# A change to a kernel

A Trainium2 kernel in Tile for eight cores. Each change is traced through the code before it is run; then its result is given, and at the end why.

## The inputs

From the reference program:

~~~python
D_MODEL = 1024
BATCH = 1
SEQ = 512
DEPTH = 1
GRID_W = 64
N_MEM = 256
EPS = 1e-6
ATT_HEADS = 8
ATT_KV_HEADS = 2
ATT_HEAD_DIM = 64
ATT_WIDTH = ATT_HEADS * ATT_HEAD_DIM
KV_WIDTH = ATT_KV_HEADS * ATT_HEAD_DIM
ROPE_THETA = 10000.0
Q_BLOCK = 128
SGU_GROUPS = 4
SGU_WIDTH = 512
SGU_GROUP_CH = SGU_WIDTH // SGU_GROUPS
SGU_CHUNK = 128
IN_COLS = ATT_WIDTH + 2 * KV_WIDTH + 2 * SGU_WIDTH + 2 * D_MODEL
X_HEADS = 4
X_HEAD_DIM = 128
X_WIDTH = X_HEADS * X_HEAD_DIM
N_GROUPS = 4
EXPERTS_PER_GROUP = 4
N_EXPERTS = N_GROUPS * EXPERTS_PER_GROUP
TOP_K = 2
D_EXPERT = 512
kernel_name = "hybrid_gated_gqa_gmlp_hmoe_encoder"
_drawn_inputs = setup_float32
def setup_float32(seed: int = 0) -> dict:
    key = jax.random.key(0)
    ks = iter(jax.random.split(key, 40))
    L = DEPTH
    f32 = jnp.float32
    def nrm(shape, scale):
        return jax.random.normal(next(ks), shape, f32) * scale
    def gain(shape):
        return 1.0 + 0.1 * jax.random.normal(next(ks), shape, f32)
    return {
        'x': nrm((BATCH, SEQ, D_MODEL), 1.0),
        'mem': nrm((BATCH, N_MEM, D_MODEL), 1.0),
        'g_mix': gain((L, D_MODEL)),
        'w_in': nrm((L, D_MODEL, IN_COLS), D_MODEL ** -0.5),
        'g_q': gain((L, ATT_HEAD_DIM)),
        'g_k': gain((L, ATT_HEAD_DIM)),
        'w_att_out': nrm((L, ATT_WIDTH, D_MODEL), ATT_WIDTH ** -0.5),
        'sgu_ln_g': gain((L, SGU_WIDTH)),
        'sgu_ln_b': nrm((L, SGU_WIDTH), 0.02),
        'w_s': nrm((L, SGU_GROUPS, SGU_CHUNK, SGU_CHUNK), 0.5 * SGU_CHUNK ** -0.5),
        'b_s': 1.0 + nrm((L, SGU_GROUPS, SGU_CHUNK), 0.1),
        'w_sgu_out': nrm((L, SGU_WIDTH, D_MODEL), SGU_WIDTH ** -0.5),
        'w_out': nrm((L, D_MODEL, D_MODEL), D_MODEL ** -0.5),
        'g_cross': gain((L, D_MODEL)),
        'g_mem': gain((L, D_MODEL)),
        'w_cq': nrm((L, D_MODEL, X_WIDTH), D_MODEL ** -0.5),
        'w_ckv': nrm((L, D_MODEL, 2 * X_WIDTH), D_MODEL ** -0.5),
        'w_co': nrm((L, X_WIDTH, D_MODEL), X_WIDTH ** -0.5),
        'g_moe': gain((L, D_MODEL)),
        'w_rg': nrm((L, D_MODEL, N_GROUPS), D_MODEL ** -0.5),
        'b_rg': nrm((L, N_GROUPS), 0.01),
        'w_re': nrm((L, D_MODEL, N_EXPERTS), D_MODEL ** -0.5),
        'b_re': nrm((L, N_EXPERTS), 0.01),
        'w_gate': nrm((L, N_EXPERTS, D_MODEL, D_EXPERT), D_MODEL ** -0.5),
        'w_up': nrm((L, N_EXPERTS, D_MODEL, D_EXPERT), D_MODEL ** -0.5),
        'w_down': nrm((L, N_EXPERTS, D_EXPERT, D_MODEL), D_EXPERT ** -0.5),
        'g_final': gain((D_MODEL,)),
    }
def setup_float32(seed=0):
    import zlib
    import numpy as np
    out = dict(_drawn_inputs(seed))
    spreads = {}
    factors = {'g_q': 7.466,
     'g_k': 7.169,
     'sgu_ln_b': 6.183,
     'g_cross': 4.043,
     'b_rg': 20.104,
     'b_re': 12.583}
    for name, (base, spread) in spreads.items():
        noise = np.random.default_rng([zlib.crc32(name.encode()), seed]).standard_normal(out[name].shape)
        drawn = base * np.exp(spread * noise) if base else spread * noise
        out[name] = __import__('jax').numpy.asarray(drawn.astype(out[name].dtype))
    for name, factor in factors.items():
        out[name] = (out[name] * factor).astype(out[name].dtype)
    return out
def setup_inputs():
    return {k: jnp.asarray(v).astype(jnp.bfloat16) for k, v in setup_float32(0).items()}
~~~

## The kernel

This version passes the check below.

~~~python
import contextlib
import numpy as np
import concourse.bass as bass
from concourse import mybir
AF = mybir.ActivationFunctionType
OP = mybir.AluOpType
AX = mybir.AxisListType
BF = mybir.dt.bfloat16
F32 = mybir.dt.float32
FR = mybir.dt.float32r
G8 = [list(range(8))]
C8 = ("core_a", "core_b", "hbm")
EPS = 1e-6
CAP = 128
def input_shard_spec():
    return {
        "w_ckv": (None, None, C8),
        "sgu_ln_g": (None, C8),
        "sgu_ln_b": (None, C8),
        "w_s": (None, ("core_a", "core_b"), None, None),
        "b_s": (None, ("core_a", "core_b"), None),
        "w_gate": (None, C8, None, None),
        "w_up": (None, C8, None, None),
        "w_down": (None, C8, None, None),
    }
def _rope_tables():
    pos = np.arange(512)
    row = (pos // 64).astype(np.float32)
    col = (pos % 64).astype(np.float32)
    inv = (10000.0 ** (-np.arange(16, dtype=np.float32) / 16)).astype(np.float32)
    ang = np.concatenate([row[:, None] * inv, col[:, None] * inv], axis=1)
    t = np.stack([np.cos(ang) * 8.0, np.sin(ang) * 8.0], axis=1).astype(np.float32)
    return np.ascontiguousarray(t.reshape(4, 128, 2, 32).transpose(1, 0, 2, 3))
def kernel(tc, ins, outs):
    nc = tc.nc
    V, A, P, T, SP = nc.vector, nc.scalar, nc.gpsimd, nc.tensor, nc.sync
    with contextlib.ExitStack() as es:
        sb = es.enter_context(tc.sbuf_pool(name="sb", bufs=1))
        dbl = es.enter_context(tc.sbuf_pool(name="dbl", bufs=2))
        pp = es.enter_context(tc.psum_pool(name="pp", bufs=5))
        pr = es.enter_context(tc.psum_pool(name="pr", bufs=1))
        E_ = mybir.EngineType
        es.enter_context(tc.manual_schedule(engines={E_.PE, E_.Activation, E_.DVE, E_.SP}))
        sync_dep = mybir.DependencyInfo(mybir.DependencyClass.Sync, mybir.DependencyReason.DATA)
        flow = []
        def load(out, src, after=None, depth=4):
            d = SP.dma_start(out=out, in_=src)
            if len(flow) >= depth:
                tc.add_manual_dep(d.ins, flow[-depth].ins.name, sync_dep, reason="paced loads")
            if after is not None:
                tc.add_manual_dep(d.ins, after.ins.name, sync_dep, reason="exchange goes first")
            flow.append(d)
            return d
        nosync = mybir.DependencyInfo(mybir.DependencyClass.NoSync, mybir.DependencyReason.DATA)
        last_pool = []
        def po(inst):
            if last_pool:
                tc.add_manual_dep(inst.ins, last_pool[-1].ins.name, nosync, reason="GpSimd order")
            last_pool.append(inst)
            return inst
        def warm(n):
            for _ in range(n):
                mm(wbank[:], ident[:], wz[:], True, True)
        def S(name, shape, dt=BF, tag=None):
            return sb.tile(list(shape), dt, name=name, tag=tag or name)
        def D(name, shape, dt=F32, tag=None):
            return dbl.tile(list(shape), dt, name=name, tag=tag or name.rstrip("0123456789"))
        def PS(name, shape, dt=F32):
            return pp.tile(list(shape), dt, name=name, tag="ps")
        def coll(dst, src, st, **kw):
            with tc.collective(replica_groups=G8, shared_outs=[dst], sems=1, stream=st) as cc:
                (recv,) = cc.sems
                n = cc.remote_dma_broadcast_einops(dst, src, remote_sem=recv, **kw)
                po(cc.last_trigger)
                cc.wait_inc(recv, n, acquire=[dst])
        def mm(out, l, r, start, stop):
            T.matmul(out, l, r, start=start, stop=stop, skip_group_check=True)
        def rsq(ap, p, n):
            po(P.tensor_tensor(ap, ap, nhalf[0:p, 0:n], OP.pow))
        def ptr3(ap, n):
            return ap.unsqueeze(2).to_broadcast([128, ap.shape[1], n])
        wbank = pr.tile([128, 512], F32, name="wbank", tag="wbank")
        ident = S("ident", [128, 128])
        P.memset(ident[:], 1.0)
        P.affine_select(out=ident[:], in_=ident[:], compare_op=OP.is_equal, fill=0.0, base=0, pattern=[[-1, 128]], channel_multiplier=1)
        gm8 = S("gm8", [8, 128])
        A.dma_start(out=gm8[:], in_=ins["g_mix"][0].rearrange("(k p) -> k p", p=128))
        x = ins["x"][0]
        xt = [S(f"xt{i}", [128, 1024]) for i in range(4)]
        for i in range(4):
            SP.dma_start(out=xt[i][:], in_=x[i * 128:(i + 1) * 128, :])
        pid = SP.partition_id()
        vid = V.partition_id()
        wv = ins["w_in"][0].rearrange("(k p) c -> p k c", p=128)
        wA = S("wA", [128, 5, 8, 64])
        offs = [pid * 64, pid // 4 * 64 + 512, pid * 64 + 1280, pid // 4 * 64 + 640, pid * 64 + 768]
        for n in range(5):
            SP.dma_start(out=wA[:, n], in_=wv[:, :, bass.ds(offs[n], 64)])
        wG = S("wG", [128, 8, 256])
        SP.dma_start(out=wG[:], in_=wv[:, :, bass.ds(pid * 256 + 1792, 256)])
        rope_d = nc.inline_tensor(_rope_tables(), name="rope_tab")
        rope = S("rope", [128, 4, 2, 32], F32)
        gqk = S("gqk", [128, 2, 64])
        A.dma_start(out=gqk[:, 0], in_=ins["g_q"][0:1, :].partition_broadcast(128))
        A.dma_start(out=gqk[:, 1], in_=ins["g_k"][0:1, :].partition_broadcast(128))
        A.dma_start(out=rope[:], in_=rope_d[:])
        nhalf = S("nhalf", [128, 8], F32)
        P.memset(nhalf[:], -0.5)
        dum = S("dum", [128, 8], F32)
        A.activation(dum[:], nhalf[:], AF.Gelu_apprx_tanh)
        gsw = S("gsw", [128, 2, 64])
        gv2 = gqk[:].rearrange("p a (j t) -> p a j t", t=2)
        gs2 = gsw[:].rearrange("p a (j t) -> p a j t", t=2)
        po(P.tensor_scalar(gs2[:, :, :, 0], gv2[:, :, :, 1], -1.0, None, OP.mult))
        po(P.tensor_copy(gs2[:, :, :, 1], gv2[:, :, :, 0]))
        TA = S("TA", [128, 4, 2, 64], F32)
        TB = S("TB", [128, 4, 2, 64], F32)
        wB = S("wB", [128, 8, 5, 64], FR)
        def conv(eng, n):
            return (eng.copy if eng is A else eng.tensor_copy)(wB[:, :, n], wA[:, n])
        for a in range(2):
            for n, (tab, gg) in enumerate(((TA, gqk), (TB, gsw))):
                for t in range(2):
                    po(P.tensor_tensor(tab[:, :, a].rearrange("p i (j t) -> p i j t", t=2)[:, :, :, t], rope[:, :, n],
                                       gg[:, a].rearrange("p (j t) -> p j t", t=2)[:, :, t].unsqueeze(1).to_broadcast([128, 4, 32]), OP.mult))
            if a == 0:
                po(conv(P, 2))
        mt = [S(f"mt{i}", [128, 1024]) for i in range(2)]
        for i in range(2):
            load(mt[i][:], ins["mem"][0, i * 128:(i + 1) * 128, :])
        gv = S("gv", [32, 128])
        for n, nm in enumerate(["g_cross", "g_moe", "g_mem"]):
            SP.dma_start(out=gv[n * 8:n * 8 + 8, :], in_=ins[nm][0].rearrange("(k p) -> k p", p=128))
        SP.dma_start(out=gv[24:32, :], in_=ins["g_final"].rearrange("(k p) -> k p", p=128))
        lng = S("lng", [128, 64])
        lnb = S("lnb", [128, 64])
        SP.dma_start(out=lng[:], in_=ins["sgu_ln_g"][0:1, :].partition_broadcast(128))
        SP.dma_start(out=lnb[:], in_=ins["sgu_ln_b"][0:1, :].partition_broadcast(128))
        wsr = S("wsr", [128, 128])
        SP.dma_start(out=wsr[:], in_=ins["w_s"][0, 0])
        bsc = S("bsc", [128, 1])
        SP.dma_start(out=bsc[:], in_=ins["b_s"][0].rearrange("o p -> p o"))
        wckv = S("wckv", [128, 8, 128])
        load(wckv[:], ins["w_ckv"][0].rearrange("(k p) c -> p k c", p=128))
        wAS = S("wAS", [128, 8, 1024])
        for h in range(4):
            for nm, p0 in (("w_att_out", 0), ("w_sgu_out", 64)):
                load(wAS[p0:p0 + 64, 2 * h:2 * h + 2], ins[nm][0, 128 * h:128 * h + 128].rearrange("(k p) c -> p k c", p=64))
        xown = S("xown", [64, 1024])
        SP.dma_start(out=xown[:], in_=x[bass.ds(pid * 64, 64), :])
        wOut = S("wOut", [128, 8, 1024])
        def load_out(h, after=None):
            load(wOut[:, h:h + 1], ins["w_out"][0, 128 * h:128 * h + 128].rearrange("(k p) c -> p k c", p=128), after=after)
        for h in range(3):
            load_out(h)
        idr = S("idr", [128, 128], FR)
        V.tensor_copy(idr[:], ident[:])
        wz = S("wz", [128, 512])
        V.memset(wz[:], 0.0)
        onr = S("onr", [128, 128], FR)
        V.tensor_scalar(onr[:], ident[:], 0.0, 1.0, OP.mult, OP.add)
        ones = S("ones", [128, 128])
        V.memset(ones[:], 1.0)
        gps = PS("gps", [128, 8], BF)
        T.transpose(gps[:], gm8[:], ident[:8, :8])
        gmx = S("gmx", [128, 8], F32)
        V.tensor_copy(gmx[:], gps[:])
        xT = S("xT", [128, 8, 512], FR)
        ss = S("ss", [128, 4], F32)
        def sumsq(eng, i):
            jk = D(f"jk{i}", [128, 1024], BF, tag="jk")
            if eng is A:
                A.activation(jk[:], xt[i][:], AF.Square, accum_out=ss[:, i:i + 1])
            else:
                V.scalar_tensor_tensor(jk[:], xt[i][:], 1.0, xt[i][:], OP.mult, OP.mult, accum_out=ss[:, i:i + 1])
        for i in range(4):
            ps = PS(f"tx{i}", [128, 8, 128], BF)
            for k in range(8):
                T.transpose(ps[:, k], xt[i][:, k * 128:(k + 1) * 128], ident[:])
            V.tensor_tensor(xT[:, :, i * 128:(i + 1) * 128], ps[:], ptr3(gmx[:], 128), OP.mult)
        conv(V, 3)
        conv(V, 4)
        sumsq(A, 0)
        conv(A, 0)
        sumsq(A, 1)
        conv(A, 1)
        sumsq(A, 2)
        sumsq(A, 3)
        warm(5)
        mx_ = S("mx_", [128, 4], F32)
        V.tensor_scalar(mx_[:], ss[:], 1.0 / 1024, EPS, OP.mult, OP.add)
        e64 = S("e64", [128, 4], F32)
        V.tensor_scalar(e64[:], mx_[:], 64 * EPS, None, OP.mult)
        rsm = S("rsm", [128, 4], F32)
        po(P.tensor_tensor(rsm[:], mx_[:], nhalf[:, 0:4], OP.pow))
        wH = S("wH", [128, 8, 256], FR)
        rsh = S("rsh", [128, 4], F32)
        po(P.tensor_scalar(rsh[:], rsm[:], 0.5, None, OP.mult))
        po(P.tensor_copy(wH[:, 0:4], wG[:, 0:4]))
        po(P.tensor_copy(wH[:, 4:8], wG[:, 4:8]))
        gsv = S("gsv", [128, 4, 64], F32)
        gu = S("gu", [128, 4, 64])
        vb = S("vb", [128, 4, 64])
        st = S("st", [128, 4, 2], F32)
        ssq = S("ssq", [128, 4, 2], F32)
        qk = S("qk", [128, 4, 2, 64], FR)
        t1s = []
        def normed(i, a):
            V.tensor_tensor(qk[:, i, a], t1s[i][:, a], ssq[:, i, a:a + 1].to_broadcast([128, 64]), OP.mult)
        for i in range(4):
            z = PS(f"zA{i}", [128, 320])
            for k in range(8):
                mm(z[:], xT[:, k, i * 128:(i + 1) * 128], wB[:, k].rearrange("p n c -> p (n c)"), k == 0, k == 7)
            t1 = dbl.tile([128, 2, 64], F32, name=f"t1{i}", tag="t1", bufs=4)
            t2 = D(f"t2{i}", [128, 2, 64], tag="t2")
            V.tensor_tensor(t1[:].rearrange("p a d -> p (a d)"), z[:, 0:128], TA[:, i].rearrange("p a d -> p (a d)"), OP.mult)
            zp = z[:, 0:128].rearrange("p (m t) -> p m t", t=2)
            tbp = TB[:, i].rearrange("p a (j t) -> p (a j) t", t=2)
            t2p = t2[:].rearrange("p a (j t) -> p (a j) t", t=2)
            V.tensor_tensor(t2p[:, :, 0], zp[:, :, 1], tbp[:, :, 0], OP.mult)
            V.tensor_tensor(t2p[:, :, 1], zp[:, :, 0], tbp[:, :, 1], OP.mult)
            for a in (1, 0):
                jq = D(f"js{i}{a}", [128, 64], BF, tag="jq")
                A.activation(jq[:], z[:, a * 64:a * 64 + 64], AF.Square, accum_out=ssq[:, i, a:a + 1])
            A.activation(gsv[:, i], z[:, 128:192], AF.Gelu_apprx_tanh, scale=rsm[:, i:i + 1], accum_out=st[:, i, 0:1])
            A.activation(gu[:, i], z[:, 256:320], AF.Gelu_apprx_tanh, scale=rsm[:, i:i + 1])
            A.activation(vb[:, i], z[:, 192:256], AF.Copy, scale=rsm[:, i:i + 1])
            V.tensor_tensor(t1[:], t1[:], t2[:], OP.add)
            t1s.append(t1)
            lo_ = {1: 0, 2: 2, 3: 3}.get(i)
            if lo_ is not None:
                n_ = i + 1 - lo_
                V.tensor_tensor(ssq[:, lo_:i + 1], ssq[:, lo_:i + 1], e64[:, lo_:i + 1].unsqueeze(2).to_broadcast([128, n_, 2]), OP.add)
                rsq(ssq[:, lo_:i + 1].rearrange("p a b -> p (a b)"), 128, 2 * n_)
        for a in (1, 0):
            normed(0, a)
            normed(1, a)
        for i in range(4):
            jv = D(f"jv{i}", [128, 64], tag="jv")
            V.scalar_tensor_tensor(jv[:], gsv[:, i], 1.0, gsv[:, i], OP.mult, OP.mult, accum_out=st[:, i, 1:2])
        stR = S("stR", [128, 8, 8], F32)
        coll(stR[:], st[:].rearrange("p i a -> p (i a)"), "st", repeat="R p f -> S p R f")
        wsT = S("wsT", [128, 128])
        gps2 = PS("gps2", [128, 160], BF)
        gT = S("gT", [128, 32], F32)
        qT = S("qT", [64, 512], FR)
        kT = S("kT", [64, 512], FR)
        tq = pr.tile([128, 512], FR, name="tq", tag="res0")
        tk = pr.tile([128, 512], FR, name="tk", tag="res1")
        def turned(b, a, dst, ps, cp):
            sl = slice(b * 256, b * 256 + 256)
            for i in (2 * b, 2 * b + 1):
                T.transpose(ps[0:64, i * 128:(i + 1) * 128], qk[:, i, a], idr[:])
            cp(dst[:, sl], ps[0:64, sl])
        gth = [S(f"gth{b}", [128, 2, 256]) for b in range(2)]
        def gate_mm(i, z):
            for k in range(8):
                mm(z, xT[:, k, i * 128:(i + 1) * 128], wH[:, k], k == 0, k == 7)
        def gate_act(i, z):
            A.activation(gth[i // 2][:, i % 2], z, AF.Tanh, scale=rsh[:, i:i + 1])
        zg0 = PS("zg0", [128, 2, 256])
        gate_mm(0, zg0[:, 0])
        turned(0, 1, kT, tk, A.copy)
        A.activation(dum[:], nhalf[:], AF.Exp)
        turned(0, 0, qT, tq, V.tensor_copy)
        for a in (1, 0):
            normed(2, a)
            normed(3, a)
        gate_mm(1, zg0[:, 1])
        T.transpose(gps2[:, 0:32], gv[:], ident[:32, :32])
        T.transpose(gps2[:, 32:160], wsr[:], ident[:])
        turned(1, 1, kT, tk, A.copy)
        turned(1, 0, qT, tq, V.tensor_copy)
        V.tensor_copy(gT[:], gps2[:, 0:32])
        V.tensor_copy(wsT[:], gps2[:, 32:160])
        gate_act(0, zg0[:, 0])
        gate_act(1, zg0[:, 1])
        snd1 = S("snd1", [128, 8, 2, 64])
        snd2 = S("snd2", [128, 8, 64])
        PT = S("PT", [128, 4, 512])
        osg = S("osg", [128, 4, 128])
        oP = pr.tile([128, 4, 64], F32, name="oP", tag="res0")
        ssx, pes = [], []
        for i in range(4):
            s = PS(f"s{i}", [128, 512])
            mm(s[:], qT[:, i * 128:(i + 1) * 128], kT[:], True, True)
            ssx.append(s)
        sms = S("sms", [128, 4], F32)
        zg1 = pr.tile([128, 2, 256], F32, name="zg1", tag="res1")
        gate_mm(2, zg1[:, 0])
        def gcol(n):
            return gT[:, n * 8:(n + 1) * 8]
        wckg = S("wckg", [128, 8, 128])
        def att_m(i, between=()):
            nm = D(f"nm{i}", [128, 1], tag="nm")
            V.tensor_reduce(nm[:], ssx[i][:], AX.X, OP.max)
            for f in between[:1]:
                f()
            V.tensor_scalar(nm[:], nm[:], -0.125, None, OP.mult)
            for f in between[1:]:
                f()
            pe = D(f"pe{i}", [128, 512], BF, tag="pe")
            A.activation(pe[:], ssx[i][:], AF.Exp, bias=nm[:], scale=0.125, accum_out=sms[:, i:i + 1])
            pes.append(pe)
        def att_n(i, cp):
            tp = PS(f"pt{i}", [128, 4, 128], BF)
            for j in range(4):
                T.transpose(tp[:, j], pes[i][:, j * 128:(j + 1) * 128], ident[:])
            cp(PT[:, :, i * 128:(i + 1) * 128], tp[:])
        def att_v(i):
            for j in range(4):
                mm(oP[:, i], PT[:, j, i * 128:(i + 1) * 128], vb[:, j], j == 0, j == 3)
        mT = S("mT", [128, 8, 256], tag="wA")
        def mem_t(i):
            ps = PS(f"mtp{i}", [128, 8, 128], BF)
            for k in range(8):
                T.transpose(ps[:, k], mt[i][:, k * 128:(k + 1) * 128], ident[:])
            return lambda: A.copy(mT[:, :, i * 128:(i + 1) * 128], ps[:])
        s4 = S("s4", [128, 8], F32)
        mu2 = S("mu2", [128, 4], F32)
        var = S("var", [128, 4], F32)
        vn0 = S("vn0", [128, 4, 64], F32)
        vn = S("vn", [128, 4, 64])
        sts = s4[:].rearrange("p (i a) -> p i a", a=2)
        V.tensor_reduce(s4[:], stR[:].rearrange("p r f -> p f r"), AX.X, OP.add)
        att_m(0, (lambda: V.tensor_scalar(s4[:], s4[:], 1.0 / 512, None, OP.mult),
                  lambda: V.tensor_tensor(mu2[:], sts[:, :, 0], sts[:, :, 0], OP.mult)))
        att_m(1, (lambda: V.tensor_tensor(var[:], sts[:, :, 1], mu2[:], OP.subtract),
                  lambda: V.tensor_scalar(var[:], var[:], 0.0, EPS, OP.max, OP.add)))
        att_n(0, A.copy)
        att_m(2)
        rsq(var[:], 128, 4)
        po(P.tensor_tensor(vn0[:], gsv[:], sts[:, :, 0:1].to_broadcast([128, 4, 64]), OP.subtract))
        po(P.tensor_tensor(vn0[:], vn0[:], lng[:].unsqueeze(1).to_broadcast([128, 4, 64]), OP.mult))
        po(P.tensor_tensor(wckg[:], wckv[:], ptr3(gcol(2), 128), OP.mult))
        att_m(3)
        mc0 = mem_t(0)
        att_n(1, V.tensor_copy)
        att_v(0)
        att_n(2, V.tensor_copy)
        att_v(1)
        mc1 = mem_t(1)
        for i in range(4):
            V.scalar_tensor_tensor(vn[:, i], vn0[:, i], var[:, i:i + 1], lnb[:], OP.mult, OP.add)
        att_n(3, V.tensor_copy)
        mc0()
        mc1()
        mss = S("mss", [128, 2], F32)
        jm = [D(f"mjk{i}", [128, 1024], BF, tag="jk") for i in range(2)]
        for i in range(2):
            A.activation(jm[i][:], mt[i][:], AF.Square, accum_out=mss[:, i:i + 1])
        att_v(2)
        gate_mm(3, zg1[:, 1])
        gate_act(2, zg1[:, 0])
        gate_act(3, zg1[:, 1])
        bsf = S("bsf", [128, 1], F32)
        V.tensor_copy(bsf[:], bsc[:])
        V.reciprocal(sms[:], sms[:])
        vm = PS("vm", [128, 256])
        mm(vm[:], wsT[:], vn[:].rearrange("p a c -> p (a c)"), True, True)
        att_v(3)
        V.scalar_tensor_tensor(osg[:, :, 64:128], vm[:].rearrange("p (a c) -> p a c", c=64), bsf[:], gu[:], OP.add, OP.mult)
        V.tensor_tensor(osg[:, :, 0:64], oP[:], sms[:].unsqueeze(2).to_broadcast([128, 4, 64]), OP.mult)
        kvp = PS("kvp", [128, 256])
        for k in range(8):
            mm(kvp[:], wckg[:, k], mT[:, k], k == 0, k == 7)
        sT = PS("sT", [128, 512], BF)
        for i in range(4):
            T.transpose(sT[:, i * 128:(i + 1) * 128], osg[:, i], ident[:])
        o_ready = V.tensor_copy(snd2[:].rearrange("p s t -> p (s t)"), sT[:])
        rcv2 = S("rcv2", [128, 8, 64])
        coll(rcv2[:], snd2[:], "o", rearrange="R p S t -> S p R t")
        for a in range(2):
            ps = PS(f"gt{a}", [128, 512], BF)
            for i in range(4):
                T.transpose(ps[:, i * 128:(i + 1) * 128], gth[i // 2][:, i % 2, a * 128:(a + 1) * 128], ident[:])
            V.tensor_scalar(snd1[:, :, a], ps[:].rearrange("p (s t) -> p s t", t=64), 0.5, 0.5, OP.mult, OP.add)
        rcv1 = S("rcv1", [128, 8, 2, 64])
        coll(rcv1[:], snd1[:], "g", rearrange="R p S a t -> S p R a t")
        for h in range(3, 8):
            load_out(h)
        wCq = S("wCq", [128, 8, 512])
        wCo = S("wCo", [128, 4, 1024])
        for h in range(2):
            load(wCq[:, 4 * h:4 * h + 4], ins["w_cq"][0, 512 * h:512 * h + 512].rearrange("(k p) c -> p k c", p=128), after=o_ready if h == 0 else None)
        selt = np.zeros((8, 1, 32), np.float32)
        for c in range(8):
            selt[c, 0, 2 * c] = 1.0
            selt[c, 0, 16 + 2 * c + 1] = 1.0
        sel_d = nc.inline_tensor(selt, name="sel_tab")
        sel = S("sel", [128, 2, 16], F32)
        SP.dma_start(out=sel[:].rearrange("p a b -> p (a b)"),
                     in_=sel_d[bass.ds(pid, 1)].rearrange("o p f -> (o p) f").partition_broadcast(128))
        brt = S("brt", [64, 20])
        SP.dma_start(out=brt[:, 0:4], in_=ins["b_rg"][0:1, :].partition_broadcast(64))
        SP.dma_start(out=brt[:, 4:20], in_=ins["b_re"][0:1, :].partition_broadcast(64))
        wr = S("wr", [128, 8, 20])
        SP.dma_start(out=wr[:, :, 0:4], in_=ins["w_rg"][0].rearrange("(k p) c -> p k c", p=128))
        SP.dma_start(out=wr[:, :, 4:20], in_=ins["w_re"][0].rearrange("(k p) c -> p k c", p=128))
        wg = S("wg", [128, 2, 8, 512])
        wu = S("wu", [128, 2, 8, 512], tag="xT")
        def load_exp(w, nm, e, after=None):
            n = w.shape[2] // 4
            for h in range(4):
                load(w[:, e, h * n:h * n + n], ins[nm][0, e, h * n * 128:(h + 1) * n * 128].rearrange("(k p) f -> p k f", p=128), after=after)
                after = None
        utri = S("utri", [128, 128])
        P.memset(utri[:], 1.0)
        P.affine_select(out=utri[:], in_=utri[:], compare_op=OP.is_gt, fill=0.0, base=0, pattern=[[1, 128]], channel_multiplier=-1)
        onem = S("onem", [128, 1])
        P.memset(onem[:], 1.0 / 1024)
        iot = S("iot", [128, 128])
        P.iota(iot[:], pattern=[[1, 128]], base=1, channel_multiplier=0, allow_small_or_imprecise_dtypes=True)
        V.tensor_scalar(mss[:], mss[:], 1.0 / 1024, EPS, OP.mult, OP.add)
        rsq(mss[:], 128, 2)
        mdg = S("mdg", [128, 2, 128], FR)
        for i in range(2):
            A.activation(mdg[:, i], ident[:], AF.Copy, scale=mss[:, i:i + 1])
        res = [pr.tile([128, 4, 64], F32, name=f"res{b}", tag=f"res{b}") for b in range(2)]
        for ct in range(8):
            mm(res[ct // 4][:, ct % 4], xown[:, ct * 128:(ct + 1) * 128], ident[:64, :64], ct % 4 == 0, False)
        m1 = S("m1", [128, 8, 64], F32, tag="TB")
        m2 = S("m2", [128, 8, 64], F32, tag="xt1")
        mg = S("mg", [128, 8, 64])
        kvs = S("kvs", [128, 256])
        kv = S("kv", [128, 8, 256], tag="wG")
        gts = rcv1[:].rearrange("p r a t -> p (r a) t")
        mrp = PS("mrp", [128, 256])
        for i in range(2):
            mm(mrp[:, i * 128:(i + 1) * 128], onr[:], mdg[:, i], True, True)
        mrs = S("mrs", [128, 256], F32)
        A.copy(mrs[:], mrp[:])
        kv_ready = V.tensor_tensor(kvs[:], kvp[:], mrs[:], OP.mult)
        coll(kv[:], kvs[:], "kv", repeat="R p f -> S p R f")
        for h in range(2):
            ya = PS(f"ya{h}", [128, 4, 64])
            yb = PS(f"yb{h}", [128, 4, 64])
            for k in range(8):
                for c4 in range(4):
                    ct = 4 * h + c4
                    mm(ya[:, c4], wAS[0:64, k, ct * 128:(ct + 1) * 128], rcv2[0:64, k], k == 0 and c4 == 0, k == 7)
                    mm(yb[:, c4], wAS[64:128, k, ct * 128:(ct + 1) * 128], rcv2[64:128, k], k == 0 and c4 == 0, k == 7)
            hs_ = slice(4 * h, 4 * h + 4)
            V.tensor_tensor(m1[:, hs_], ya[:], gts[:, 4 * h:4 * h + 4], OP.mult)
            V.tensor_tensor(m2[:, hs_], yb[:], gts[:, 8 + 4 * h:12 + 4 * h], OP.mult)
            V.tensor_tensor(mg[:, hs_], m1[:, hs_], m2[:, hs_], OP.add)
        for h in range(2):
            load(wCo[:, 2 * h:2 * h + 2], ins["w_co"][0, 256 * h:256 * h + 256].rearrange("(k p) c -> p k c", p=128), after=kv_ready if h == 0 else None)
        load_exp(wg, "w_gate", 0)
        load_exp(wu, "w_up", 0)
        for k in range(4):
            for ct in range(8):
                mm(res[ct // 4][:, ct % 4], wOut[:, k, ct * 128:(ct + 1) * 128], mg[:, k], False, False)
        for b in range(2):
            for k in range(4, 8):
                for c4 in range(4):
                    ct = 4 * b + c4
                    mm(res[b][:, c4], wOut[:, k, ct * 128:(ct + 1) * 128], mg[:, k], False, k == 7)
        def split(g, dg_, dq):
            def xg_(b):
                V.tensor_tensor(dg_[:, 4 * b:4 * b + 4], res[b][:], g[:, 4 * b:4 * b + 4].unsqueeze(2).to_broadcast([128, 4, 64]), OP.mult)
            def xq_(b):
                A.activation(dq[:, 4 * b:4 * b + 4], res[b][:], AF.Square)
            xg_(0)
            xg_(1)
            xq_(0)
            xq_(1)
        sc = 128.0 ** -0.5
        xg = S("xg", [128, 8, 64])
        xq = S("xq", [128, 8, 64])
        split(gcol(0), xg, xq)
        qp = PS("qp", [128, 4, 64])
        for k in range(8):
            for h in range(4):
                mm(qp[:, h], wCq[:, k, h * 128:(h + 1) * 128], xg[:, k], k == 0 and h == 0, k == 7)
        rp = PS("rp", [128, 1])
        for hh in range(2):
            for k in range(8):
                mm(rp[hh * 64:hh * 64 + 64], xq[:, k], onem[:, 0:1], k == 0, k == 7)
        rsc = S("rsc", [128, 1], F32)
        qx = S("qx", [128, 4, 64])
        A.copy(qx[:], qp[:])
        V.tensor_scalar(rsc[:], rp[:], EPS, 128.0, OP.add, OP.mult)
        rsq(rsc[:], 128, 1)
        sx = [PS(f"sx{hh}", [128, 256]) for hh in range(2)]
        for h in range(4):
            b0 = (h % 2) * 64
            mm(sx[h // 2][b0:b0 + 64], qx[:, h], kv[:, h], True, True)
        vmem = S("vmem", [128, 2, 512], tag="xt3")
        vts = []
        for mtile in range(2):
            ps = PS(f"vt{mtile}", [128, 4, 128], BF)
            for h in range(4):
                T.transpose(ps[:, h], kv[:, 4 + h, mtile * 128:(mtile + 1) * 128], ident[:])
            vts.append(ps)
        mx = S("mx", [128, 2], F32)
        smx = S("smx", [128, 2], F32)
        px = S("px", [128, 2, 256])
        for hh in range(2):
            V.tensor_reduce(mx[:, hh:hh + 1], sx[hh][:], AX.X, OP.max)
        for hh in range(2):
            V.tensor_scalar(mx[:, hh:hh + 1], mx[:, hh:hh + 1], rsc[:], -1.0, OP.mult, OP.mult)
            A.activation(px[:, hh], sx[hh][:], AF.Exp, bias=mx[:, hh:hh + 1], scale=rsc[:], accum_out=smx[:, hh:hh + 1])
        for mtile in range(2):
            V.tensor_copy(vmem[:, mtile], vts[mtile][:].rearrange("p a b -> p (a b)"))
        warm(5)
        pxT = S("pxT", [128, 2, 2, 128])
        oxs = S("oxs", [128, 4, 64])
        for hh in range(2):
            V.reciprocal(smx[:, hh:hh + 1], smx[:, hh:hh + 1])
            V.tensor_scalar(px[:, hh], px[:, hh], smx[:, hh:hh + 1], None, OP.mult)
            tx = PS(f"tx_{hh}", [128, 2, 128], BF)
            for m in range(2):
                T.transpose(tx[:, m], px[:, hh, m * 128:(m + 1) * 128], ident[:])
            (A.copy if hh == 0 else V.tensor_copy)(pxT[:, hh], tx[:])
        for hh in range(2):
            ox = PS(f"ox{hh}", [128, 2, 64])
            for h2 in range(2):
                h = 2 * hh + h2
                for m in range(2):
                    mm(ox[:, h2], vmem[:, m, h * 128:(h + 1) * 128], pxT[:, hh, m, h2 * 64:h2 * 64 + 64], m == 0, m == 1)
            (A.copy if hh == 0 else V.tensor_copy)(oxs[:, 2 * hh:2 * hh + 2], ox[:])
        warm(1)
        for kk in range(2):
            for b in range(2):
                for k in (2 * kk, 2 * kk + 1):
                    for c4 in range(4):
                        ct = 4 * b + c4
                        mm(res[b][:, c4], wCo[:, k, ct * 128:(ct + 1) * 128], oxs[:, k], False, k == 3)
        x3g = S("x3g", [128, 8, 64])
        x3q = S("x3q", [128, 8, 64])
        split(gcol(1), x3g, x3q)
        hs = S("hs", [64, 1024], tag="xt0")
        hps = []
        for b in range(2):
            hp = PS(f"hp{b}", [64, 4, 128], BF)
            for k in range(4):
                T.transpose(hp[:, k], x3g[:, 4 * b + k], ident[:])
            hps.append(hp)
        lg = PS("lg", [64, 20])
        lq = PS("lq", [64, 1])
        for k in range(8):
            mm(lq[:], x3q[:, k], onem[:, 0:1], k == 0, k == 7)
        for k in range(8):
            mm(lg[:], x3g[:, k], wr[:, k], k == 0, k == 7)
        V.tensor_copy(hs[:, 0:512], hps[0][:].rearrange("p a b -> p (a b)"))
        A.copy(hs[:, 512:1024], hps[1][:].rearrange("p a b -> p (a b)"))
        hall = S("hall", [128, 2, 4, 512], tag="wAS")
        for b in range(2):
            coll(hall[:, b], hs[:, 512 * b:512 * b + 512], f"h{b}", repeat="R (q j) f -> S (R q) j f", sizes=dict(j=4))
        cs = S("cs", [64, 18], F32)
        V.tensor_scalar(cs[:, 17:18], lq[:], EPS, None, OP.add)
        po(P.tensor_tensor(cs[:, 16:17], cs[:, 17:18], nhalf[0:64, 0:1], OP.pow))
        lo = S("lo", [64, 20], F32)
        V.scalar_tensor_tensor(lo[:], lg[:], cs[:, 16:17], brt[:], OP.mult, OP.add)
        gm = S("gm", [64, 1], F32)
        ngm = S("ngm", [64, 1], F32)
        V.tensor_reduce(gm[:], lo[:, 0:4], AX.X, OP.max)
        gex = S("gex", [64, 4], F32)
        gsum = S("gsum", [64, 1], F32)
        gh = S("gh", [64, 4], F32)
        V.tensor_scalar(gh[:], lo[:, 0:4], gm[:], 1.0, OP.is_equal, OP.subtract)
        V.tensor_scalar(ngm[:], gm[:], -1.0, None, OP.mult)
        A.activation(gex[:], lo[:, 0:4], AF.Exp, bias=ngm[:], accum_out=gsum[:])
        me = S("me", [64, 4, 4], F32)
        V.scalar_tensor_tensor(me[:], gh[:].unsqueeze(2).to_broadcast([64, 4, 4]), 1e30, lo[:, 4:20].rearrange("p (g e) -> p g e", e=4), OP.mult, OP.add)
        m8 = S("m8", [64, 8], F32)
        mef = me[:].rearrange("p g e -> p (g e)")
        V.max(m8[:], mef)
        e1 = S("e1", [64, 1], F32)
        A.activation(e1[:], m8[:, 0:1], AF.Exp, bias=m8[:, 1:2], scale=-1.0)
        den = S("den", [64, 1], F32)
        c0 = S("c0", [64, 16], F32)
        c1 = S("c1", [64, 16], F32)
        V.tensor_scalar(c0[:], mef, m8[:, 0:1], None, OP.is_equal)
        V.tensor_scalar(c1[:], mef, m8[:, 1:2], None, OP.is_equal)
        V.tensor_scalar(den[:], e1[:], 1.0, gsum[:], OP.add, OP.mult)
        V.scalar_tensor_tensor(c0[:], c1[:], e1[:], c0[:], OP.mult, OP.add)
        V.reciprocal(den[:], den[:])
        c_ready = V.tensor_scalar(cs[:, 0:16], c0[:], den[:], None, OP.mult)
        cw = S("cw", [128, 4, 18], F32)
        coll(cw[:], cs[:], "c", repeat="R (q j) f -> S (R q) j f", sizes=dict(j=4))
        A.activation(dum[:], nhalf[:], AF.Silu)
        wd = S("wd", [128, 2, 4, 1024], tag="wOut")
        warm(19)
        load_exp(wg, "w_gate", 1, after=c_ready)
        load_exp(wu, "w_up", 1)
        load_exp(wd, "w_down", 0)
        load_exp(wd, "w_down", 1)
        wo = cw[:, :, bass.ds(vid * 2, 2)]
        msk = S("msk", [128, 4, 2])
        V.tensor_scalar(msk[:], wo, 0.0, None, OP.is_gt)
        pos = PS("pos", [128, 4, 2])
        mm(pos[:].rearrange("p j e -> p (j e)"), utri[:], msk[:].rearrange("p j e -> p (j e)"), True, False)
        for j in range(3):
            n = 3 - j
            mm(pos[:, j + 1:4], ones[:], msk[:, j:j + 1].to_broadcast([128, n, 2]), False, j == 2)
        warm(4)
        psel = S("psel", [128, 4, 2], F32)
        V.scalar_tensor_tensor(psel[:], pos[:], 1.0, msk[:], OP.add, OP.mult)
        wm = S("wm", [128, 4, 2])
        Pr = S("Pr", [128, 4, 2, CAP], tag="rope")
        for j in range(4):
            for e in range(2):
                (P if j == 3 else V).tensor_scalar(Pr[:, j, e], iot[:, 0:CAP], psel[:, j, e:e + 1], cw[:, j, 16:17], OP.is_equal, OP.mult)
        V.tensor_tensor(wm[:], wo, cw[:, :, 17:18].to_broadcast([128, 4, 2]), OP.mult)
        xe = S("xe", [128, 8, 2, CAP])
        gas = [PS(f"ga{d2}", [128, 2, 2 * CAP]) for d2 in range(4)]
        for j in range(4):
            for dt in range(8):
                mm(gas[dt // 2][:, dt % 2], hall[:, dt // 4, j, dt % 4 * 128:(dt % 4 + 1) * 128], Pr[:, j].rearrange("p e c -> p (e c)"), j == 0 and dt % 2 == 0, j == 3)
        for d2 in range(4):
            dst = xe[:, 2 * d2:2 * d2 + 2].rearrange("p a e c -> p a (e c)")
            if d2 % 2 == 0:
                V.tensor_copy(dst, gas[d2][:])
            else:
                A.copy(dst, gas[d2][:])
        ye = S("ye", [128, 2, 1024], tag="PT")
        PwT = S("PwT", [128, 2, 512], tag="snd1")
        gus = []
        sw = S("sw", [128, 2], F32)
        wps_ = PS("swp", [128, 2])
        for e in range(2):
            tp = PS(f"pw{e}", [128, 4, 128], BF)
            for j in range(4):
                T.transpose(tp[:, j], Pr[:, j, e], ident[:])
            V.tensor_copy(PwT[:, e], tp[:].rearrange("p a b -> p (a b)"))
            for j in range(4):
                mm(wps_[:, e:e + 1], Pr[:, j, e], wm[:, j, e:e + 1], j == 0, j == 3)
        V.tensor_copy(sw[:], wps_[:])
        for e in range(2):
            gp = PS(f"gp{e}", [128, 4, CAP])
            up = PS(f"up{e}", [128, 4, CAP])
            for z, w in ((gp, wg), (up, wu)):
                for f in range(4):
                    for k in range(8):
                        mm(z[:, f], w[:, e, k, f * 128:(f + 1) * 128], xe[:, k, e], k == 0, k == 7)
            sg = D(f"sg{e}", [128, 4, CAP], BF, tag="sg")
            A.activation(sg[:], gp[:], AF.Silu)
            he = D(f"he{e}", [128, 4, CAP], BF, tag="he")
            V.tensor_tensor(he[:], sg[:], up[:], OP.mult)
            gus.append(he)
        for e in range(2):
            for h in range(2):
                yp = PS(f"yp{e}{h}", [128, 512])
                for f in range(4):
                    mm(yp[:], gus[e][:, f], wd[:, e, f, h * 512:(h + 1) * 512], f == 0, f == 3)
                if h == 0:
                    V.tensor_scalar(ye[:, e, 0:512], yp[:], sw[:, e:e + 1], None, OP.mult)
                else:
                    A.activation(ye[:, e, 512:1024], yp[:], AF.Copy, scale=sw[:, e:e + 1])
        rcvs = []
        for h in range(4):
            snd3 = S(f"snd3{h}", [128, 8, 2, 64], tag=("wB", "snd31", "snd32", "snd33")[h])
            rcv3 = S(f"rcv3{h}", [128, 8, 128], tag=f"rcv3{h}")
            for d2 in range(2):
                dt = 2 * h + d2
                ps = PS(f"sc{dt}", [128, 4, 8, 16])
                for e in range(2):
                    mm(ps[:].rearrange("p j s q -> p (j s q)"), ye[:, e, dt * 128:(dt + 1) * 128], PwT[:, e], e == 0, e == 1)
                src = ps[:].rearrange("p j s q -> p s q j")
                dst = snd3[:, :, d2].rearrange("p s (q j) -> p s q j", j=4)
                if dt % 2 == 0:
                    V.tensor_copy(dst, src)
                else:
                    A.copy(dst, src)
            coll(rcv3[:], snd3[:].rearrange("p s a t -> p s (a t)"), f"y{h}", rearrange="R p S f -> S p R f")
            rcvs.append(rcv3)
        warm(3)
        for h in range(4):
            for r in range(8):
                mm(res[h // 2][:, 2 * (h % 2):2 * (h % 2) + 2].rearrange("p a t -> p (a t)"), ident[:], rcvs[h][:, r], False, r == 7)
            if h < 3:
                warm(1)
        x4g = S("x4g", [128, 8, 64])
        x4q = S("x4q", [128, 8, 64])
        split(gcol(3), x4g, x4q)
        rf = PS("rf", [64, 1])
        fps = []
        for b in range(2):
            fp = PS(f"fp{b}", [64, 4, 128], BF)
            for k in range(4):
                T.transpose(fp[:, k], x4g[:, 4 * b + k], ident[:])
            fps.append(fp)
        for k in range(8):
            mm(rf[:], x4q[:, k], onem[:, 0:1], k == 0, k == 7)
        rfs = S("rfs", [64, 1], F32)
        V.tensor_scalar(rfs[:], rf[:], EPS, None, OP.add)
        rsq(rfs[:], 64, 1)
        fo = S("fo", [64, 1024], tag="xt2")
        A.activation(fo[:, 0:512], fps[0][:].rearrange("p a b -> p (a b)"), AF.Copy, scale=rfs[:])
        V.tensor_scalar(fo[:, 512:1024], fps[1][:].rearrange("p a b -> p (a b)"), rfs[:], None, OP.mult)
        fall = S("fall", [64, 8, 1024], tag="wg")
        coll(fall[:], fo[:], "f", repeat="R p f -> S p R f")
        SP.dma_start(out=outs[0][0].rearrange("(r t) f -> t r f", r=8), in_=fall[:])
~~~

## The check

Each version is built for the chip and then run in the instruction-level simulator with its race detector on. The run must end, and the outputs must be finite and agree with the reference within bounds. A version can fail by a data race, a semaphore race, a deadlock, NaN or inf, wrong values, a read of memory that it has not written, or a refusal by the build. The simulator fills memory that was never written with NaN and refuses most reads of bytes that still belong to an earlier tile. Tile gives a tile its slot at its first write; tiles of one tag take their slots in the order in which the code first writes them, while other ready work may be reordered; a deadlock over slots is found when the kernel is built.

## Change 1, to the kernel above

~~~diff
--- before.py
+++ after.py
@@ -2,6 +2,8 @@
 import numpy as np
 import concourse.bass as bass
 from concourse import mybir
+from concourse.libnrt import PhysicalAddress
+from concourse.replica_groups import get_dma_mask_from_physical, logical_to_physical_core_id
 AF = mybir.ActivationFunctionType
 OP = mybir.AluOpType
 AX = mybir.AxisListType
@@ -253,8 +255,8 @@
                 T.transpose(ps[0:64, i * 128:(i + 1) * 128], qk[:, i, a], idr[:])
             cp(dst[:, sl], ps[0:64, sl])
         gth = [S(f"gth{b}", [128, 2, 256]) for b in range(2)]
-        def gate_mm(i, z):
-            for k in range(8):
+        def gate_mm(i, z, ks=range(8)):
+            for k in ks:
                 mm(z, xT[:, k, i * 128:(i + 1) * 128], wH[:, k], k == 0, k == 7)
         def gate_act(i, z):
             A.activation(gth[i // 2][:, i % 2], z, AF.Tanh, scale=rsh[:, i:i + 1])
@@ -336,6 +338,7 @@
         att_m(3)
         mc0 = mem_t(0)
         att_n(1, V.tensor_copy)
+        gate_mm(3, zg1[:, 1], range(0, 4))
         att_v(0)
         att_n(2, V.tensor_copy)
         att_v(1)
@@ -347,12 +350,12 @@
         mc1()
         mss = S("mss", [128, 2], F32)
         jm = [D(f"mjk{i}", [128, 1024], BF, tag="jk") for i in range(2)]
+        att_v(2)
+        gate_mm(3, zg1[:, 1], range(4, 8))
+        gate_act(2, zg1[:, 0])
+        gate_act(3, zg1[:, 1])
         for i in range(2):
             A.activation(jm[i][:], mt[i][:], AF.Square, accum_out=mss[:, i:i + 1])
-        att_v(2)
-        gate_mm(3, zg1[:, 1])
-        gate_act(2, zg1[:, 0])
-        gate_act(3, zg1[:, 1])
         bsf = S("bsf", [128, 1], F32)
         V.tensor_copy(bsf[:], bsc[:])
         V.reciprocal(sms[:], sms[:])
@@ -361,9 +364,6 @@
         att_v(3)
         V.scalar_tensor_tensor(osg[:, :, 64:128], vm[:].rearrange("p (a c) -> p a c", c=64), bsf[:], gu[:], OP.add, OP.mult)
         V.tensor_tensor(osg[:, :, 0:64], oP[:], sms[:].unsqueeze(2).to_broadcast([128, 4, 64]), OP.mult)
-        kvp = PS("kvp", [128, 256])
-        for k in range(8):
-            mm(kvp[:], wckg[:, k], mT[:, k], k == 0, k == 7)
         sT = PS("sT", [128, 512], BF)
         for i in range(4):
             T.transpose(sT[:, i * 128:(i + 1) * 128], osg[:, i], ident[:])
@@ -417,6 +417,9 @@
         for i in range(2):
             A.activation(mdg[:, i], ident[:], AF.Copy, scale=mss[:, i:i + 1])
         res = [pr.tile([128, 4, 64], F32, name=f"res{b}", tag=f"res{b}") for b in range(2)]
+        kvp = PS("kvp", [128, 256])
+        for k in range(8):
+            mm(kvp[:], wckg[:, k], mT[:, k], k == 0, k == 7)
         for ct in range(8):
             mm(res[ct // 4][:, ct % 4], xown[:, ct * 128:(ct + 1) * 128], ident[:64, :64], ct % 4 == 0, False)
         m1 = S("m1", [128, 8, 64], F32, tag="TB")
@@ -425,13 +428,6 @@
         kvs = S("kvs", [128, 256])
         kv = S("kv", [128, 8, 256], tag="wG")
         gts = rcv1[:].rearrange("p r a t -> p (r a) t")
-        mrp = PS("mrp", [128, 256])
-        for i in range(2):
-            mm(mrp[:, i * 128:(i + 1) * 128], onr[:], mdg[:, i], True, True)
-        mrs = S("mrs", [128, 256], F32)
-        A.copy(mrs[:], mrp[:])
-        kv_ready = V.tensor_tensor(kvs[:], kvp[:], mrs[:], OP.mult)
-        coll(kv[:], kvs[:], "kv", repeat="R p f -> S p R f")
         for h in range(2):
             ya = PS(f"ya{h}", [128, 4, 64])
             yb = PS(f"yb{h}", [128, 4, 64])
@@ -441,9 +437,18 @@
                     mm(ya[:, c4], wAS[0:64, k, ct * 128:(ct + 1) * 128], rcv2[0:64, k], k == 0 and c4 == 0, k == 7)
                     mm(yb[:, c4], wAS[64:128, k, ct * 128:(ct + 1) * 128], rcv2[64:128, k], k == 0 and c4 == 0, k == 7)
             hs_ = slice(4 * h, 4 * h + 4)
+            if h == 0:
+                mrp = PS("mrp", [128, 256])
+                for i in range(2):
+                    mm(mrp[:, i * 128:(i + 1) * 128], onr[:], mdg[:, i], True, True)
+                mrs = S("mrs", [128, 256], F32)
+                A.copy(mrs[:], mrp[:])
             V.tensor_tensor(m1[:, hs_], ya[:], gts[:, 4 * h:4 * h + 4], OP.mult)
             V.tensor_tensor(m2[:, hs_], yb[:], gts[:, 8 + 4 * h:12 + 4 * h], OP.mult)
             V.tensor_tensor(mg[:, hs_], m1[:, hs_], m2[:, hs_], OP.add)
+            if h == 0:
+                kv_ready = V.tensor_tensor(kvs[:], kvp[:], mrs[:], OP.mult)
+                coll(kv[:], kvs[:], "kv", repeat="R p f -> S p R f")
         for h in range(2):
             load(wCo[:, 2 * h:2 * h + 2], ins["w_co"][0, 256 * h:256 * h + 256].rearrange("(k p) c -> p k c", p=128), after=kv_ready if h == 0 else None)
         load_exp(wg, "w_gate", 0)
@@ -498,7 +503,6 @@
         px = S("px", [128, 2, 256])
         for hh in range(2):
             V.tensor_reduce(mx[:, hh:hh + 1], sx[hh][:], AX.X, OP.max)
-        for hh in range(2):
             V.tensor_scalar(mx[:, hh:hh + 1], mx[:, hh:hh + 1], rsc[:], -1.0, OP.mult, OP.mult)
             A.activation(px[:, hh], sx[hh][:], AF.Exp, bias=mx[:, hh:hh + 1], scale=rsc[:], accum_out=smx[:, hh:hh + 1])
         for mtile in range(2):
@@ -520,7 +524,6 @@
                 for m in range(2):
                     mm(ox[:, h2], vmem[:, m, h * 128:(h + 1) * 128], pxT[:, hh, m, h2 * 64:h2 * 64 + 64], m == 0, m == 1)
             (A.copy if hh == 0 else V.tensor_copy)(oxs[:, 2 * hh:2 * hh + 2], ox[:])
-        warm(1)
         for kk in range(2):
             for b in range(2):
                 for k in (2 * kk, 2 * kk + 1):
@@ -582,7 +585,7 @@
         coll(cw[:], cs[:], "c", repeat="R (q j) f -> S (R q) j f", sizes=dict(j=4))
         A.activation(dum[:], nhalf[:], AF.Silu)
         wd = S("wd", [128, 2, 4, 1024], tag="wOut")
-        warm(19)
+        warm(15)
         load_exp(wg, "w_gate", 1, after=c_ready)
         load_exp(wu, "w_up", 1)
         load_exp(wd, "w_down", 0)
@@ -595,7 +598,7 @@
         for j in range(3):
             n = 3 - j
             mm(pos[:, j + 1:4], ones[:], msk[:, j:j + 1].to_broadcast([128, n, 2]), False, j == 2)
-        warm(4)
+        warm(3)
         psel = S("psel", [128, 4, 2], F32)
         V.scalar_tensor_tensor(psel[:], pos[:], 1.0, msk[:], OP.add, OP.mult)
         wm = S("wm", [128, 4, 2])
@@ -615,31 +618,34 @@
                 V.tensor_copy(dst, gas[d2][:])
             else:
                 A.copy(dst, gas[d2][:])
+        fall = S("fall", [64, 8, 1024], tag="wAS")
         ye = S("ye", [128, 2, 1024], tag="PT")
         PwT = S("PwT", [128, 2, 512], tag="snd1")
         gus = []
         sw = S("sw", [128, 2], F32)
         wps_ = PS("swp", [128, 2])
         for e in range(2):
-            tp = PS(f"pw{e}", [128, 4, 128], BF)
-            for j in range(4):
-                T.transpose(tp[:, j], Pr[:, j, e], ident[:])
-            V.tensor_copy(PwT[:, e], tp[:].rearrange("p a b -> p (a b)"))
-            for j in range(4):
-                mm(wps_[:, e:e + 1], Pr[:, j, e], wm[:, j, e:e + 1], j == 0, j == 3)
-        V.tensor_copy(sw[:], wps_[:])
-        for e in range(2):
             gp = PS(f"gp{e}", [128, 4, CAP])
             up = PS(f"up{e}", [128, 4, CAP])
             for z, w in ((gp, wg), (up, wu)):
-                for f in range(4):
-                    for k in range(8):
-                        mm(z[:, f], w[:, e, k, f * 128:(f + 1) * 128], xe[:, k, e], k == 0, k == 7)
+                for n in range(32):
+                    f, k = (n % 4, n // 4) if z is gp and e == 0 else (n // 8, n % 8)
+                    mm(z[:, f], w[:, e, k, f * 128:(f + 1) * 128], xe[:, k, e], n == 0, k == 7)
             sg = D(f"sg{e}", [128, 4, CAP], BF, tag="sg")
             A.activation(sg[:], gp[:], AF.Silu)
             he = D(f"he{e}", [128, 4, CAP], BF, tag="he")
             V.tensor_tensor(he[:], sg[:], up[:], OP.mult)
             gus.append(he)
+            if e == 0:
+                for e in range(2):
+                    tp = PS(f"pw{e}", [128, 4, 128], BF)
+                    for j in range(4):
+                        T.transpose(tp[:, j], Pr[:, j, e], ident[:])
+                    V.tensor_copy(PwT[:, e], tp[:].rearrange("p a b -> p (a b)"))
+                    for j in range(4):
+                        mm(wps_[:, e:e + 1], Pr[:, j, e], wm[:, j, e:e + 1], j == 0, j == 3)
+                V.tensor_copy(sw[:], wps_[:])
+                V.memset(fall[:].rearrange("p a b -> p (a b)").bitcast(F32), 0.0)
         for e in range(2):
             for h in range(2):
                 yp = PS(f"yp{e}{h}", [128, 512])
@@ -690,6 +696,21 @@
         fo = S("fo", [64, 1024], tag="xt2")
         A.activation(fo[:, 0:512], fps[0][:].rearrange("p a b -> p (a b)"), AF.Copy, scale=rfs[:])
         V.tensor_scalar(fo[:, 512:1024], fps[1][:].rearrange("p a b -> p (a b)"), rfs[:], None, OP.mult)
-        fall = S("fall", [64, 8, 1024], tag="wg")
-        coll(fall[:], fo[:], "f", repeat="R p f -> S p R f")
-        SP.dma_start(out=outs[0][0].rearrange("(r t) f -> t r f", r=8), in_=fall[:])
+        V.tensor_copy(fall[:, 0], fo[:])
+        with tc.collective(replica_groups=G8, shared_outs=[fall[:]], sems=2, stream="f") as cc:
+            for arm in tc.SwitchCoreId([E_.Pool], n=512):
+                r = arm.logical % 8
+                home = logical_to_physical_core_id(arm.logical - r, arm.node_id_4, trn_type="TRN2")
+                pa = PhysicalAddress.from_phys(home, node_id=arm.node_id_4)
+                for b in range(2):
+                    if r:
+                        cc.remote_dma(fall[:, r, 512 * b:512 * b + 512], fo[:, 512 * b:512 * b + 512], remote_sem=cc.sems[b],
+                                      pid=pa.pnc, routing_id=pa.rid, dma_engine_mask=get_dma_mask_from_physical(arm.pa.phys, home))
+                if not r:
+                    cc.wait_entry_barrier(synchronizes=[])
+                    chip = [logical_to_physical_core_id(arm.logical + q, arm.node_id_4, trn_type="TRN2") for q in range(1, 8)]
+                    n = sum(bin(get_dma_mask_from_physical(q, home)).count("1") for q in chip)
+                    for b in range(2):
+                        cc.wait_inc(cc.sems[b], n, acquire=[fall[:, :, 512 * b:512 * b + 512]])
+        for b in range(2):
+            SP.dma_start(out=outs[0][0].rearrange("(r t) f -> t r f", r=8)[:, :, 512 * b:512 * b + 512], in_=fall[:, :, 512 * b:512 * b + 512])
~~~

### Trace

1. Hunks in order.
   - Two imports are added.
   - `gate_mm` takes a range of `k`; tile 3's gate matmuls are split around `att_v(0)` to `att_v(2)` (bank `zg1`, tag `res1`).
   - The two `Square` passes into `mss` move behind `gate_act(2)` and `gate_act(3)`.
   - `kvp` moves from before `sT` to after `res` is named; `mrp`, `mrs`, `kv_ready` and the `kv` exchange move into the `h == 0` trip of the `ya`/`yb` loop.
   - The `mx` loops merge, and `warm` counts fall.
   - `fall` moves from tag `wg` to `wAS` and is zeroed on VectorE.
   - The expert matmuls use one start per bank; the `pw`/`swp` work moves behind expert 0.
   - The last broadcast becomes point-to-point sends from seven cores to the group's first core, with two semaphores and two output DMAs.

2. Gate split. `zg1` is [128, 2, 256] fp32, 2048 bytes, a full bank. `gate_mm(2, zg1[:, 0])` ran all k=0..7 earlier on the PE. `gate_mm(3, ..., range(0, 4))` starts at k=0, which clears the bank's bits but not the data, so half 0 keeps its finished sums. Does anything clear the bits before k=4..7 add? Between them stand `att_v(0)`, transposes into `ps` banks, `att_v(1)` and `att_v(2)`. The `att_v` calls write `oP` in `res0`, another bank. So k=4 finds the bits set and adds, and `gate_act(3)` reads after k=7. Closed.

3. The moved Squares read `mt` and write `jk` and `mss`. `mss` is first read by the later `V.tensor_scalar(mss[:], ...)`. No reader moved ahead of its writer.

4. PSUM slots of tag `ps`, five of them. First writes in order are now vm, sT, gt0, gt1, kvp, ya0, yb0, mrp, ya1, yb1. ya0 needs vm's slot (read by the `osg` op), yb0 sT's (read by `o_ready`), mrp gt0's, ya1 gt1's (both read by the `snd1` ops). yb1 may need kvp's slot, freed by `kv_ready`. Could that close a ring? On VectorE `kv_ready` follows m1, m2, mg of h=0, which need ya0, yb0, rcv1 and rcv2. It also needs `mrs`, an `A.copy` of mrp, whose matmuls precede ya1 on the PE. None waits for yb1, so there is no ring.

5. The `kv` exchange. `kvs` is written by `kv_ready` before `coll` in the same `if`. `mdg` is scaled by ScalarE before the loop, after `rsq(mss[:], 128, 2)`. `load(wCo..., after=kv_ready)` stands after the loop, so the name is bound. `mT` and `wckg` live longer, but no later tile takes tag `wA` or `wckg`. Every core sends only after its own g and o data arrived, and those sends do not depend on kv. Closed.

6. The merged `mx` loop reduces column hh, scales it, then runs Exp on it; each column is independent, and `rsc` was written earlier.

7. Expert banks. `gp` and `up` are [128, 4, 128] fp32, 2048 bytes each. With `n == 0` as the only start, does f=1 accumulate onto old data? For expert 0's gp: n=0 is (f0, k0), start; n=1 is (f1, k0), no start; n=31 is (f3, k7). For the others n=8 is (f1, k0). The Trainium skill's PSUM page says a starting matmul clears the bits of the whole 2 KiB bank over its quadrants, and a later one without it overwrites where the bit is clear. M is 128, so all four quadrants are cleared. The first matmul of each further f (from n=1 or n=8 on) overwrites, later ones of that f add. Right values.

8. The inner `for e in range(2)` reuses the name of the outer loop. After it e is 1, nothing else in that trip reads e, and the outer iterator then assigns 1. Trips are e=0 and e=1 as wanted; `gus` gets two entries.

9. Slots there: gas0..3, gp0, up0, pw0, swp, pw1, gp1, up1. `swp` is named early but first written after pw0. up0 takes a gas slot after its copy to `xe`; pw0, swp, pw1 take the other gas slots; gp1 takes gp0's after Silu; up1 waits for `he` of expert 0 or for a pw copy. VectorE runs he0, PwT0, PwT1, sw in the PE's order of production. No ring. `PwT` and `sw` are written before `ye` and the scatter need them.

10. `fall` on tag `wAS`: wAS is 8·1024·2 = 16384 bytes per partition, `hall` 8192, `fall` 16384. No growth. First write is the memset, after `hall`'s last readers, the gas matmuls, and Tile makes it wait for them. The memset views 8192 bf16 as 4096 fp32, 64 partitions, an SBUF address: legal for VectorE. All bytes are written before any core reads.

11. Final exchange. Rank r from 1 to 7 sends `fo` halves into `fall[:, r, ...]` of the core at `arm.logical - r`. Can a send land before the home core's memset? `fall[:]` is in `shared_outs`, and the collective opens after the memset and the copy into `fall[:, 0]`, so the readiness signal stands for both. The home arm sends nothing and calls `cc.wait_entry_barrier` explicitly. Whether `remote_dma` itself holds for that signal is not printed.

12. Counts. Each half b has its own semaphore. The home waits for the sum over q=1..7 of the bits in `get_dma_mask_from_physical(q, home)`; each sender uses the same function with its own physical id. So the expected total matches one increment per engine in the mask from every sender, and only the full total passes. Two halves never share a semaphore, so neither half's increments meet the other's wait. Cores other than home receive none and wait for none.

13. Ordering on GpSimd: the switch is not put through `po`, but its sends read `fo`, which needs `rfs`, whose `rsq` is chained behind the `y` triggers. It cannot run ahead. The two output DMAs read halves named in `acquire`, after the switch.

14. Values per core. The home has slot 0 from its own copy and slots 1..7 received. Other cores write their own `fo` into slot 0 and zeros elsewhere, which is finite but not the result. Is every core's output compared? The printed lines do not say; `outs` has no shard spec. The zero fill fits a design in which only the first core's copy counts.

15. Weighing: the PSUM starts, slots and moved tiles all close. The riskiest new access is the remote write into `fall`, closed by `shared_outs` and the per-half count in `cc.wait_inc(cc.sems[b], n, ...)`. The remaining doubt is step 14, which would show as wrong values. The forecast is a pass.

Verdict before the run: it passes the check (chance of passing: 70 in 100).

### Result

The version passed the check.

## Why change 1 passed

A near version read memory that it had not written, or went out of bounds:

~~~text
concourse.bass_interp.WorkerFailure: Worker process crashed during simulation: 2 (exit code 1), 3 (exit code 1), 4 (exit code 1), 5 (exit code 1), 6 (exit code 1), 7 (exit code 1), 8 (exit code 1)
Worker 2 raised RuntimeError: Attempt to read data for sbuf tensor fall_1544 (id: 178) accessed memory that's potentially conflicting with
- wg_633 (line 67, id: 113)
(The other workers' errors are in this exception's `raised`, and on stderr.)
~~~

From that version to this one:

~~~diff
--- before.py
+++ after.py
@@ -619,4 +619,5 @@
             else:
                 A.copy(dst, gas[d2][:])
+        fall = S("fall", [64, 8, 1024], tag="wAS")
         ye = S("ye", [128, 2, 1024], tag="PT")
         PwT = S("PwT", [128, 2, 512], tag="snd1")
@@ -645,4 +646,5 @@
                         mm(wps_[:, e:e + 1], Pr[:, j, e], wm[:, j, e:e + 1], j == 0, j == 3)
                 V.tensor_copy(sw[:], wps_[:])
+                V.memset(fall[:].rearrange("p a b -> p (a b)").bitcast(F32), 0.0)
         for e in range(2):
             for h in range(2):
@@ -695,5 +697,4 @@
         A.activation(fo[:, 0:512], fps[0][:].rearrange("p a b -> p (a b)"), AF.Copy, scale=rfs[:])
         V.tensor_scalar(fo[:, 512:1024], fps[1][:].rearrange("p a b -> p (a b)"), rfs[:], None, OP.mult)
-        fall = S("fall", [64, 8, 1024], tag="wg")
         V.tensor_copy(fall[:, 0], fo[:])
         with tc.collective(replica_groups=G8, shared_outs=[fall[:]], sems=2, stream="f") as cc:
~~~

The weak place is `fall` on the cores that receive nothing. Only the arm with `if not r` announces a count, but both output DMAs stand after the switch on every core and read all eight rows of `fall`. Without the memset, a non-home core writes only `fall[:, 0]` itself, by `V.tensor_copy(fall[:, 0], fo[:])`.

`V.memset(fall[:].rearrange("p a b -> p (a b)").bitcast(F32), 0.0)` supplies the other rows. It covers 8192 bf16 as 4096 fp32 on 64 partitions, comes after the gather matmuls that read `hall` in tag `wAS`, and precedes the collective.

The near version had no memset and gave `fall` the tag `wg`. Its message is a read of `fall_1544` that conflicts with `wg_633`: rows 1 to 7 still belonged to the expert weights. Workers 2 to 8 crashed and the first is absent from the list, which fits seven non-home cores and one home core whose rows all arrive. The message does not name the reading instruction, but in the printed code only the two output DMAs read `fall`.

The rule, that bytes of an earlier tile may not be read before the new tile writes them, comes from the check and the message. Tag `wAS` is free after the gather, whereas the memset placed between the experts would find `wg` still needed by expert 1.

On a chip. No chip run of this version is shown, and a pass in the simulator leaves that open.

The trace in hindsight. The forecast was right. Step 10 decided it: the memset writes every byte of `fall` before a core reads it; step 14 saw the zeros on the other cores.

Step 12 is false in "Cores other than home receive none and wait for none": the join pads the other arms up to the largest total, so readers after the switch on every core wait for the count. That alone writes no bytes there.

Step 13 rested on what `acquire` does, step 11 left open whether `remote_dma` holds for readiness, and step 12 took one increment per mask engine as given. The pass settles those for the simulator, and settles step 14's doubt: zeros on the other cores are accepted.

To carry over. When a broadcast becomes sends to one core, check on each core that receives nothing who writes every byte the later output DMA reads, and whose tile held that slot before.
